# Second MLP product: staggered weight switch-over, stepwise raw weight preparation, and an earlier hand-over between the two MLP phases

A Trainium2 kernel in Tile, reviewed for correctness before it was run.

## The reference

~~~python
import math
import jax, jax.numpy as jnp
from jax import lax
import numpy as np
D_MODEL = 1024
BATCH = 1
SEQ = 2048
DEPTH = 1
GRID_W = 64
CTX_LEN = 256
D_HYENA = 512
D_GLA = D_MODEL - D_HYENA
GLA_HEADS = 4
GLA_DK = D_GLA // 2
GLA_DV = D_GLA
GLA_HEAD_DK = GLA_DK // GLA_HEADS
GLA_HEAD_DV = GLA_DV // GLA_HEADS
GATE_RANK = 16
GATE_NORMALIZER = 16.0
GLA_CHUNK = 64
SHORT_CONV = 3
FILTER_EMB = 33
FILTER_BANDS = (FILTER_EMB - 1) // 2
FILTER_HIDDEN = 64
FAST_DECAY_PCT = 0.3
SLOW_DECAY_PCT = 1.5
DECAY_TARGET = 1e-2
D_FF = 4 * D_MODEL
EPS = 1e-6
PROJ_WIDTHS = (3 * D_HYENA, GLA_DK, GLA_DK, GLA_DV, GLA_DV, GATE_RANK, GATE_RANK)
PROJ_SPLITS = tuple(int(s) for s in np.cumsum(PROJ_WIDTHS)[:-1])
N_IN = sum(PROJ_WIDTHS)
kernel_name = 'hybrid_hyena_gla_prefix_dit'
def _rms_norm(x, g):
    xf = x.astype(jnp.float32)
    y = xf * lax.rsqrt(jnp.mean(xf * xf, axis=-1, keepdims=True) + EPS)
    return (y * g.astype(jnp.float32)).astype(x.dtype)
def _sq_relu_mlp(h, w1, w2):
    return jnp.square(jax.nn.relu(h @ w1)) @ w2
def _short_conv(u, w, b):
    t = u.shape[-2]
    pad = SHORT_CONV // 2
    up = jnp.pad(u, [(0, 0)] * (u.ndim - 2) + [(pad, pad), (0, 0)])
    out = b
    for j in range(SHORT_CONV):
        out = out + w[j] * up[..., j:j + t, :]
    return out
def _hyena_spectrum(length, w1, b1, w2, b2, w3, b3, freq, wout):
    f32 = jnp.float32
    t = jnp.linspace(0.0, 1.0, length, dtype=f32)[:, None]
    w = 2.0 * math.pi * jnp.arange(length, dtype=f32) / length
    f = jnp.linspace(1e-4, FILTER_BANDS - 1, FILTER_BANDS, dtype=f32)
    ang = w[:, None] * f[None, :]
    z = jnp.concatenate([t, jnp.cos(ang), -jnp.sin(ang)], axis=-1)
    fr = freq.astype(f32)
    hdn = jnp.sin(fr * (z @ w1.astype(f32) + b1.astype(f32)))
    hdn = jnp.sin(fr * (hdn @ w2.astype(f32) + b2.astype(f32)))
    hdn = jnp.sin(fr * (hdn @ w3.astype(f32) + b3.astype(f32)))
    h = (hdn @ wout.astype(f32)).reshape(length, 2, D_HYENA)
    min_decay = math.log(DECAY_TARGET) / SLOW_DECAY_PCT
    max_decay = math.log(DECAY_TARGET) / FAST_DECAY_PCT
    deltas = jnp.abs(jnp.linspace(min_decay, max_decay, D_HYENA, dtype=f32))
    h = h * jnp.exp(-t * deltas)[:, None, :]
    kern = jnp.concatenate([h[:, 0], jnp.zeros((1, D_HYENA), f32), h[:0:-1, 1]], axis=0)
    kern = kern * lax.rsqrt(jnp.sum(kern * kern, axis=0, keepdims=True) + EPS)
    return jnp.fft.rfft(kern, axis=0)
def _long_conv(u, spec, bias):
    length = u.shape[1]
    uf = u.astype(jnp.float32)
    y = jnp.fft.irfft(jnp.fft.rfft(uf, n=2 * length, axis=1) * spec, n=2 * length, axis=1)[:, :length]
    return (y + uf * bias.astype(jnp.float32)).astype(u.dtype)
def _hyena_gate_conv(u, spec, bias):
    x0, x1, v = jnp.split(u, 3, axis=-1)
    return x0 * _long_conv(x1 * v, spec, bias)
def _to_heads(z, n_heads):
    b, t, w = z.shape
    return z.reshape(b, t, n_heads, w // n_heads).transpose(0, 2, 1, 3)
def _log_gate(gr, w, b):
    lg = jax.nn.log_sigmoid(gr.astype(jnp.float32) @ w.astype(jnp.float32) + b.astype(jnp.float32))
    return _to_heads(lg / GATE_NORMALIZER, GLA_HEADS)
def _gla_chunked(q, k, v, lg, s0):
    bsz, nh, t, dk = q.shape
    dv = v.shape[-1]
    n = t // GLA_CHUNK
    q = q.reshape(bsz, nh, n, GLA_CHUNK, dk)
    k = k.reshape(bsz, nh, n, GLA_CHUNK, dk)
    lg = lg.reshape(bsz, nh, n, GLA_CHUNK, dk)
    v = v.reshape(bsz, nh, n, GLA_CHUNK, dv)
    b = jnp.cumsum(lg, axis=3)
    b_last = b[:, :, :, -1:, :]
    q_in = q * jnp.exp(b)
    k_in = k * jnp.exp(-b)
    k_end = k * jnp.exp(b_last - b)
    mask = jnp.tril(jnp.ones((GLA_CHUNK, GLA_CHUNK), dtype=bool))
    att = jnp.where(mask, jnp.einsum('bhncd,bhnsd->bhncs', q_in, k_in), 0.0)
    o_intra = jnp.einsum('bhncs,bhnse->bhnce', att, v)
    ds = jnp.einsum('bhnsd,bhnse->nbhde', k_end, v)
    decay = jnp.moveaxis(jnp.exp(b_last[:, :, :, 0, :]), 2, 0)
    def step(s, inp):
        d, dsn = inp
        return d[..., None] * s + dsn, s
    s_final, s_start = lax.scan(step, s0, (decay, ds))
    o_inter = jnp.einsum('bhncd,nbhde->bhnce', q_in, s_start)
    return (o_intra + o_inter).reshape(bsz, nh, t, dv), s_final
def _gla_final_state(k, v, lg):
    b = jnp.cumsum(lg, axis=2)
    return jnp.einsum('bhtd,bhte->bhde', k * jnp.exp(b[:, :, -1:] - b), v)
def _rev(a):
    return jnp.flip(a, axis=2)
def _gla_bidir(q, k, v, lg_f, lg_b, s_f0, s_b0):
    o_f, s_f = _gla_chunked(q, k, v, lg_f, s_f0)
    o_b, s_b = _gla_chunked(_rev(q), _rev(k), _rev(v), _rev(lg_b), s_b0)
    return o_f + _rev(o_b), s_f, s_b
def _gla_heads(q, k, v):
    f32 = jnp.float32
    qh = _to_heads(q.astype(f32), GLA_HEADS) * (GLA_HEAD_DK ** -0.5)
    return qh, _to_heads(k.astype(f32), GLA_HEADS), _to_heads(v.astype(f32), GLA_HEADS)
def _gla_output(o, og, g_norm):
    on = o * lax.rsqrt(jnp.mean(o * o, axis=-1, keepdims=True) + EPS) * g_norm.astype(jnp.float32)
    bsz, _, t, _ = o.shape
    y = on.transpose(0, 2, 1, 3).reshape(bsz, t, GLA_DV)
    return (y * jax.nn.silu(og.astype(jnp.float32))).astype(og.dtype)
def setup_inputs(seed: int = 0) -> dict:
    key = jax.random.key(seed)
    ks = jax.random.split(key, 29)
    D = D_MODEL
    L = DEPTH
    def nrm(i, shape, scale):
        return scale * jax.random.normal(ks[i], shape, jnp.float32)
    return {
        'x': nrm(0, (BATCH, SEQ, D), 1.0),
        'c': nrm(1, (BATCH, D), 1.0),
        'ctx': nrm(2, (BATCH, CTX_LEN, D), 1.0),
        'c_ctx': nrm(3, (D,), 1.0),
        'w_ada': nrm(4, (L, D, 6 * D), 0.5 * D ** -0.5),
        'b_ada': nrm(5, (L, 6 * D), 0.02),
        'norm_mix': 1.0 + nrm(6, (L, D), 0.05),
        'norm_mlp': 1.0 + nrm(7, (L, D), 0.05),
        'w_in': nrm(8, (L, D, N_IN), D ** -0.5),
        'conv_w': nrm(9, (L, SHORT_CONV, 3 * D_HYENA), SHORT_CONV ** -0.5),
        'conv_b': nrm(10, (L, 3 * D_HYENA), 0.02),
        'filt_w1': nrm(11, (L, FILTER_EMB, FILTER_HIDDEN), FILTER_EMB ** -0.5),
        'filt_b1': nrm(12, (L, FILTER_HIDDEN), 0.1),
        'filt_w2': nrm(13, (L, FILTER_HIDDEN, FILTER_HIDDEN), FILTER_HIDDEN ** -0.5),
        'filt_b2': nrm(14, (L, FILTER_HIDDEN), 0.1),
        'filt_w3': nrm(15, (L, FILTER_HIDDEN, FILTER_HIDDEN), FILTER_HIDDEN ** -0.5),
        'filt_b3': nrm(16, (L, FILTER_HIDDEN), 0.1),
        'filt_freq': 1.0 + nrm(17, (L, FILTER_HIDDEN), 0.1),
        'filt_wout': nrm(18, (L, FILTER_HIDDEN, 2 * D_HYENA), FILTER_HIDDEN ** -0.5),
        'hyena_bias': nrm(19, (L, D_HYENA), 0.5),
        'gk_w_fwd': nrm(20, (L, GATE_RANK, GLA_DK), GATE_RANK ** -0.5),
        'gk_b_fwd': nrm(21, (L, GLA_DK), 0.1),
        'gk_w_bwd': nrm(22, (L, GATE_RANK, GLA_DK), GATE_RANK ** -0.5),
        'gk_b_bwd': nrm(23, (L, GLA_DK), 0.1),
        'gla_norm': 1.0 + nrm(24, (L, GLA_HEAD_DV), 0.05),
        'w_out': nrm(25, (L, D, D), D ** -0.5),
        'w_mlp1': nrm(26, (L, D, D_FF), D ** -0.5),
        'w_mlp2': nrm(27, (L, D_FF, D), D_FF ** -0.5),
        'norm_final': 1.0 + nrm(28, (D,), 0.05),
    }
def reference(x, c, ctx, c_ctx, w_ada, b_ada, norm_mix, norm_mlp, w_in, conv_w, conv_b,
              filt_w1, filt_b1, filt_w2, filt_b2, filt_w3, filt_b3, filt_freq, filt_wout,
              hyena_bias, gk_w_fwd, gk_b_fwd, gk_w_bwd, gk_b_bwd, gla_norm, w_out,
              w_mlp1, w_mlp2, norm_final):
    bsz, seq, _ = x.shape
    rows = seq // GRID_W
    ctx_len = ctx.shape[1]
    for l in range(DEPTH):
        last = l == DEPTH - 1
        filt = (filt_w1[l], filt_b1[l], filt_w2[l], filt_b2[l], filt_w3[l], filt_b3[l], filt_freq[l], filt_wout[l])
        mod = jax.nn.silu(c) @ w_ada[l] + b_ada[l]
        mod_c = jax.nn.silu(c_ctx) @ w_ada[l] + b_ada[l]
        sh1, sc1, g1, sh2, sc2, g2 = jnp.split(mod[:, None, :], 6, axis=-1)
        csh1, csc1, cg1, csh2, csc2, cg2 = jnp.split(mod_c, 6)
        h_lat = _rms_norm(x, norm_mix[l]) * (1.0 + sc1) + sh1
        h_ctx = _rms_norm(ctx, norm_mix[l]) * (1.0 + csc1) + csh1
        hy_l, q_l, k_l, v_l, og_l, gf_l, gb_l = jnp.split(h_lat @ w_in[l], PROJ_SPLITS, axis=-1)
        hy_c, q_c, k_c, v_c, og_c, gf_c, gb_c = jnp.split(h_ctx @ w_in[l], PROJ_SPLITS, axis=-1)
        qh_c, kh_c, vh_c = _gla_heads(q_c, k_c, v_c)
        lgf_c = _log_gate(gf_c, gk_w_fwd[l], gk_b_fwd[l])
        lgb_c = _log_gate(gb_c, gk_w_bwd[l], gk_b_bwd[l])
        if last:
            s_f = _gla_final_state(kh_c, vh_c, lgf_c)
            s_b = _gla_final_state(_rev(kh_c), _rev(vh_c), _rev(lgb_c))
        else:
            zeros = jnp.zeros((bsz, GLA_HEADS, GLA_HEAD_DK, GLA_HEAD_DV), jnp.float32)
            o_c, s_f, s_b = _gla_bidir(qh_c, kh_c, vh_c, lgf_c, lgb_c, zeros, zeros)
        qh_l, kh_l, vh_l = _gla_heads(q_l, k_l, v_l)
        lgf_l = _log_gate(gf_l, gk_w_fwd[l], gk_b_fwd[l])
        lgb_l = _log_gate(gb_l, gk_w_bwd[l], gk_b_bwd[l])
        o_l, _, _ = _gla_bidir(qh_l, kh_l, vh_l, lgf_l, lgb_l, s_f, s_b)
        y_gla_l = _gla_output(o_l, og_l, gla_norm[l])
        u_l = _short_conv(hy_l.reshape(bsz, rows, GRID_W, 3 * D_HYENA), conv_w[l], conv_b[l])
        u_l = u_l.reshape(bsz, seq, 3 * D_HYENA)
        y_hy_l = _hyena_gate_conv(u_l, _hyena_spectrum(seq, *filt), hyena_bias[l])
        x = x + g1 * (jnp.concatenate([y_hy_l, y_gla_l], axis=-1) @ w_out[l])
        h2 = _rms_norm(x, norm_mlp[l]) * (1.0 + sc2) + sh2
        x = x + g2 * _sq_relu_mlp(h2, w_mlp1[l], w_mlp2[l])
        if not last:
            u_c = _short_conv(hy_c, conv_w[l], conv_b[l])
            y_hy_c = _hyena_gate_conv(u_c, _hyena_spectrum(ctx_len, *filt), hyena_bias[l])
            y_gla_c = _gla_output(o_c, og_c, gla_norm[l])
            ctx = ctx + cg1 * (jnp.concatenate([y_hy_c, y_gla_c], axis=-1) @ w_out[l])
            h2c = _rms_norm(ctx, norm_mlp[l]) * (1.0 + csc2) + csh2
            ctx = ctx + cg2 * _sq_relu_mlp(h2c, w_mlp1[l], w_mlp2[l])
    return _rms_norm(x, norm_final)
_drawn_inputs = setup_inputs
def setup_inputs(seed=0):
    import zlib
    import numpy as np
    out = dict(_drawn_inputs(seed))
    spreads = {}
    factors = {'ctx': 6.812,
     'c_ctx': 8.0,
     'conv_b': 3.144,
     'gk_w_fwd': 3.499,
     'gk_b_fwd': 8.0,
     'gk_w_bwd': 3.904,
     'gk_b_bwd': 8.0,
     'gla_norm': 8.0,
     'norm_mlp': 3.457}
    for name, (base, spread) in spreads.items():
        noise = np.random.default_rng([zlib.crc32(name.encode()), seed]).standard_normal(out[name].shape)
        drawn = base * np.exp(spread * noise) if base else spread * noise
        out[name] = __import__('jax').numpy.asarray(drawn.astype(out[name].dtype))
    for name, factor in factors.items():
        out[name] = (out[name] * factor).astype(out[name].dtype)
    return out
~~~

## The kernel before

This version passed the check below.

Parts that the change does not touch are left out, as marked.

~~~python
import math
from contextlib import ExitStack
from itertools import islice
import numpy as np
import concourse.bass as bass
from concourse import mybir
from concourse._compat import with_exitstack
F32 = mybir.dt.float32
F32R = mybir.dt.float32r
I32 = mybir.dt.int32
AF = mybir.ActivationFunctionType
ALU = mybir.AluOpType
PSUM = bass.MemoryType.PSUM
DRAM = bass.MemoryType.DRAM
P = 128
D = 1024
T = 2048
TC = 256
KD = D // P
DH = 512
NH = 4
FF = 4096
L = 4096
EPS = 1e-6
MAGIC = 12582912.0
TWO_PI = 2.0 * math.pi
PI_LO = 3.1415925
# ... lines 28 to 105 left out
SILC, B_ADA, NMIX, NMLP, CONVW, CONVB, HB, GKB, FLT, TKC, IDC, NPRM = (
# ... lines 107 to 160 left out
W = dict(filt=14.0, n0=0.74, ms=4, m0=0.3, mpe=5, ma=1.6, mb=0.1, ctx=70.0, kern=80.0, c_norm=0.5, c_gap=5.0,
# ... lines 162 to 179 left out
def hybrid_block(ctx: ExitStack, tc, a, out, dbg=None):
# ... lines 181 to 188 left out
    def probe(name, ap):
        if dbg is not None and name in dbg:
            dma(dbg[name], ap)
    def mm3(ps, lh, ll, rh, rl, first, last):
        mm(ps, lh, rh, start=first, stop=False)
        mm(ps, lh, rl, start=False, stop=False)
        mm(ps, ll, rh, start=False, stop=last)
    def split(hi, lo, src):
        nc.scalar.copy(hi, src)
        dve.tensor_sub(lo, src, hi.bitcast(F32))
    dr = ctx.enter_context(tc.tile_pool(name="dram", bufs=1, space=DRAM))
    d_s = dr.tile([32, 128, DH], F32, name="d_s")
    d_s0 = dr.tile([1, DH], F32, name="d_s0")
    d_q = dr.tile([2, 256, T], F32, name="d_q")
    d_ki = dr.tile([2, 256, T], F32, name="d_ki")
    d_kt = dr.tile([NH, P, 16, 2, 64], F32, name="d_kt")
    d_dec = dr.tile([2, 256, 32], F32, name="d_dec")
    d_v = dr.tile([T, 512], F32, name="d_v")
    d_og = dr.tile([T, 512], F32, name="d_og")
    d_u = dr.tile([DH, T], F32, name="d_u")
    d_x0 = dr.tile([DH, T], F32, name="d_x0")
    d_yt = dr.tile([D, T], F32, name="d_yt")
    d_x1 = dr.tile([T, D], F32, name="d_x1")
    d_h2 = dr.tile([2, 4, P, 4, 512], F32, name="d_h2")
    d_g2 = dr.tile([P, D], F32, name="d_g2")
    d_m = dr.tile([2, 16, P, 4, 7, P], F32, name="d_m")
    psp = ctx.enter_context(tc.tile_pool(name="psp", bufs=8, space=PSUM))
    def pt(name="ps"):
        return psp.tile([P, 512], F32, tag="ps", bufs=8, name=name)
    def sb(name, side="left", stack=ctx):
        return stack.enter_context(tc.tile_pool(name=name, bufs=1, side=side, reuse_waits="tile"))
    cp = sb("const")
    cp.tile([P, 112], F32, name="pad")
    prm = cp.tile([P, NPRM], F32, name="prm")
    dma(prm[:], a["prm"])
    ident = prm[:, IDC:IDC + P]
    mhalf = cp.tile([P, 8], F32, name="mhalf")
    gps.memset(mhalf[:], -0.5)
    ones = cp.tile([P, P], F32, name="ones")
    gps.memset(ones[:], 1.0)
    sil = cp.tile([P, 16], F32, name="sil")
    mod = cp.tile([P, 16, 2], F32, name="mod")
    scl = cp.tile([P, 2, 8], F32, name="scl")
    mod2 = cp.tile([P, 32], F32, name="mod2")
    scl2 = cp.tile([P, 8], F32, name="scl2")
    normc = cp.tile([P, 4], F32, name="normc")
    s0 = cp.tile([P, NH, P], F32, name="s0")
    ua = cp.tile([P, 256], F32, name="ua")
    iy = cp.tile([P, 64], F32, name="iy")
    def rstd_of(pool, ss, n, scale, tag):
        v = pool.tile([P, n], F32, tag=tag, bufs=4, name=tag)
# ... lines 240 to 246 left out
    def ht_block(pool):
        return [pool.tile([P, KD, 512], F32R, tag=t, bufs=1, name=t) for t in ("hth", "htl")]
    def load_w(src):
        n = src.shape[-1]
        hi, lo = (wp.tile([P, KD * 264], F32R, tag=t, bufs=2, name=t)[:, 0:KD * n].rearrange("p (k n) -> p k n", k=KD)
                  for t in ("whi", "wlo"))
        for h in range(2):
            raw = wp.tile([P, 4 * 272], F32, tag="raw", bufs=1, name="raw")
# ... lines 255 to 259 left out
    gw = wp.tile([P, 2, 256], F32, name="gw")
    def gate_chain(pool, d, j, z, n, mask):
        b = prm[:, GKB + 2 * d + j:GKB + 2 * d + j + 1]
        t1 = pool.tile([P, n], F32, tag="gt1", bufs=2, name="gt1")
        lg = pool.tile([P, n], F32, tag="glg", bufs=2, name="glg")
# ... lines 265 to 274 left out
    def norm_in(src, nt, junk):
        xs = []
        for i in range(nt):
            xt = sp.tile([P, D], F32, tag="xt", bufs=4, name="xt")
            dma(xt[:], src[i * P:(i + 1) * P, :])
            ss = sp.tile([P, 1], F32, tag="ss", bufs=4, name="ss")
# ... lines 281 to 285 left out
    def norm_out(xs, hi, lo, s):
        n = len(xs) * P
        for k in range(KD):
# ... lines 289 to 291 left out
            tt = sp.tile([P, 512], F32, tag="tt", bufs=2, name="tt")
# ... lines 293 to 299 left out
    with ExitStack() as ek:
        xp = sb("xp", stack=ek)
        kp = sb("kp", side="right", stack=ek)
        g = kp.tile([P, T], F32, name="g")
        fpk = kp.tile([P, 1536], F32, name="fpk")
        dma(fpk[:, 0:384], a["fpk"][:, 0:384])
        wo, ka, nd = fpk[:, 384:896], fpk[:, 896:1024], fpk[:, 1024:1536]
        sqa = kp.tile([P, 512], F32, name="sqa")
        def kt_(tag, name):
            return kp.tile([P, DH], F32, tag=tag, bufs=2, name=name)
        zrow = kp.tile([1, 256], F32, name="zrow")
        gps.memset(zrow[:], 0.0)
        fb = kp.tile([P, 4], F32, name="fb")
# ... lines 313 to 318 left out
        def load_zt():
            zt = kp.tile([66, T], F32, tag="za0", bufs=1, name="zt")
# ... lines 321 to 343 left out
        def load_ada(j, tag):
            wt = wp.tile([P, KD * 264], F32R, tag=tag, bufs=2, name="wada")
# ... lines 346 to 349 left out
        def mod_pe(js):
            for j in js:
# ... lines 352 to 357 left out
                mr = kp.tile([2, 256], F32, tag="mr", bufs=2, name="mr")
# ... lines 359 to 362 left out
        def mod_dve(js):
            for j in js:
                wf = load_ada(j, "wlo")
                for s in range(2):
                    ac = xp.tile([P, TC], F32, tag="ke", bufs=2, name="ac")[:]
# ... lines 368 to 396 left out
        def context_steps():
# ... lines 398 to 404 left out
            hch = xp.tile([P, KD, TC], F32R, name="hch")
            hcl = xp.tile([P, KD, TC], F32R, name="hcl")
# ... lines 407 to 409 left out
            vc = xp.tile([P, 2, 512], F32, name="vc")
            gc = xp.tile([P, 2, 32], F32, name="gc")
# ... lines 412 to 426 left out
            gct = xp.tile([32, TC], F32, name="gct")
# ... lines 428 to 431 left out
            one_m = xp.tile([P, TC], F32, name="one_m")
            gps.memset(one_m[:], 1.0)
            kts = xp.tile([P, 2, 2, 2, P], F32, name="kts")
            kc = xp.tile([P, 2, TC], F32, name="kc")
# ... lines 436 to 449 left out
            def c2(t):
                j, d = divmod(t, 2)
                bb = cs_[t]
                ke = xp.tile([P, TC], F32, tag="ke", bufs=2, name="ke")
# ... lines 454 to 477 left out
        def kernel_steps():
            for hc in range(2):
                cs = slice(hc * 256, (hc + 1) * 256)
                zk = [kp.tile([P, 64, 64], F32, tag=f"za{i}", bufs=1, name=f"zk{i}") for i in range(2)]
                st = {}
                def gen(t):
# ... lines 484 to 500 left out
                    st[t] = kn
                def first(t):
                    kn = st.pop(t)
                    p2 = pt("pk")
# ... lines 505 to 508 left out
                    for i in range(2):
                        z4 = zk[i][:].rearrange("p w (a r) -> p w a r", r=32)
                        (nc.scalar.copy if i else dve.tensor_copy)(
                            z4[:, :, :, 2 * t:2 * t + 2],
                            p2[:, i * 256:(i + 1) * 256].rearrange("p (s a w) -> p w a s", s=2, a=2))
                yield from staged(16, gen, first, w=W["k_gen"])
                pn = pt("pn")
                for i in range(2):
# ... lines 517 to 519 left out
                sqs = kp.tile([P, 2], F32, tag="sqs", bufs=2, name="sqs")
# ... lines 521 to 524 left out
                tap = kp.tile([P, 4], F32, tag="tap", bufs=2, name="tap")
# ... lines 526 to 545 left out
                def second(t):
# ... lines 547 to 549 left out
                    for s in range(2):
                        q = (kk + s) % 4
                        mm(pu[:, s * 256:(s + 1) * 256], dff[:, q * P:(q + 1) * P], zt[:, s * 256:(s + 1) * 256],
                           start=True, stop=True)
                    ks = kt_("kb", "ks")
                    nc.scalar.copy(ks[:], pu[:])
                    k3 = ks[:].rearrange("p (k c) -> p k c", k=2)
# ... lines 557 to 563 left out
                yield from staged(16, fetch, turn, second, w=W["k_turn"])
        run((kernel_steps(), W["kern"]), (context_steps(), W["ctx"]))
    probe("s0", s0[:])
    probe("normc", normc[:])
    eb1 = ctx.enter_context(ExitStack())
    hpb, hpc = sb("htb", side="right", stack=eb1), sb("htc", stack=e1)
    hts.append(ht_block(hpb))
    ap = sb("ap", stack=e1)
    gnb = ap.tile([P, NH, P], F32, name="gnb")
    for h in range(NH):
        dma(gnb[:, h, :], a["gla_norm"].partition_broadcast(P))
    gnf = gnb[:].rearrange("p h n -> p (h n)")
    gt = ap.tile([P, 512], F32, name="gt")
    dma(ua[:], a["dft_u"])
    dma(iy[:], a["dft_y"])
    rst = ap.tile([P, 512], F32, name="rst")
    dma(rst[:], a["reset"])
    def token_major(grp, w, tbs):
        c0 = 264 * grp
        hi, lo = w
        vn = max(0, min(264, 512 - c0))
        on = min(1024 - c0, 264) - vn
        o0 = max(0, c0 - 512)
        for tb in tbs:
            if grp == 3:
                gs = ap.tile([P, 4, 32], F32, tag="gs", bufs=2, name="gs")
            for i in range(4):
                pp = pt("pv")
                ts = slice(i * P, (i + 1) * P)
                for k in range(KD):
                    mm3(pp[:, 0:264], hts[tb][0][:, k, ts], hts[tb][1][:, k, ts], hi[:, k, :], lo[:, k, :],
                        k == 0, k == KD - 1)
                rows = slice(tb * 512 + i * P, tb * 512 + (i + 1) * P)
                st = ap.tile([P, 512], F32, tag=("gt1", "glg")[i % 2], bufs=2, name="st")
                if vn:
                    dve.tensor_copy(st[:, 0:vn], pp[:, 0:vn])
                    dma(d_v[rows, c0:c0 + vn], st[:, 0:vn])
                if on:
                    act(st[:, vn:vn + on], pp[:, vn:vn + on], AF.Silu)
                    gps.tensor_mul(st[:, vn:vn + on], st[:, vn:vn + on], gnf[:, o0:o0 + on])
                    dma(d_og[rows, o0:o0 + on], st[:, vn:vn + on])
                if grp == 3:
                    dve.tensor_copy(gs[:, i, :], pp[:, 232:264])
# ... lines 607 to 612 left out
    def mod_block(j):
        ac = ap.tile([P, P], F32, tag="mac", bufs=2, name="mac")
        for h in range(2):
            wt = ap.tile([P, 4, P], F32, tag="mwt", bufs=2, name="mwt")
# ... lines 617 to 625 left out
        dve.tensor_add(mod2[:, j:j + 1], pm[:, 0:1], prm[:, B_ADA + 16 + j:B_ADA + 17 + j])
    def wide(ps, wh, wl, c0, tb):
        for k in range(KD):
            mm3(ps[:], wh[:, k, c0:c0 + P], wl[:, k, c0:c0 + P], hts[tb][0][:, k, :], hts[tb][1][:, k, :],
                k == 0, k == KD - 1)
    def gates(tbs):
# ... lines 632 to 634 left out
        def chain(t):
            j, tb = steps[t]
            rows = slice(j * P, (j + 1) * P)
            gr = slice(tb * 32, (tb + 1) * 32)
            for d in range(2):
                pz = pt("pz")
                mm(pz[:], gw[gr, d, rows], gt[gr, :], start=True, stop=True, tile_position=(tb * 32, 0))
                bb = gate_chain(ap, d, j, pz[:], 512, rst[:])
                eb = ap.tile([P, 512], F32, tag="eb", bufs=4, name="eb")
                en = ap.tile([P, 512], F32, tag="en", bufs=4, name="en")
                ed = ap.tile([P, 512], F32, tag="ed", bufs=4, name="ed")
# ... lines 646 to 652 left out
                dc = ap.tile([P, 8], F32, tag="dc", bufs=2, name="dc")
                gps.tensor_copy(dc[:], eb[:].rearrange("p (n c) -> p n c", c=64)[:, :, e0_])
                dma(d_dec[d, rows, tb * 8:(tb + 1) * 8], dc[:])
                es[t, d] = (eb, en, ed)
        def main(t):
            j, tb = steps[t]
            rows, cols = slice(j * P, (j + 1) * P), slice(tb * 512, (tb + 1) * 512)
            if j not in ws:
                ws[j] = load_w(a["wi_qk"][j])
# ... lines 662 to 664 left out
            for d in range(2):
# ... lines 666 to 668 left out
                dve.tensor_mul(ed[:], ed[:], pk[:])
                dma(d_q[d, rows, cols], eb[:])
                dma(d_ki[d, rows, cols], en[:])
        def turn(t):
            j, tb = steps[t]
            kt = [ap.tile([P, 4, 2, 64], F32, tag="glg", bufs=2, name="kt") for h in range(2)]
# ... lines 675 to 681 left out
            for h in range(2):
                dma(d_kt[2 * j + h, :, 4 * tb:4 * tb + 4], kt[h][:])
        run((staged(len(steps), chain, main, turn), 1))
    def conv(ps, ct, dst):
        w = lambda j: prm[:, CONVW + 12 * j + ct:CONVW + 12 * j + ct + 1]
        act(dst[:], ps[:], AF.Identity, bias=prm[:, CONVB + ct:CONVB + ct + 1], scale=w(1))
        o3 = dst[:].rearrange("p (n c) -> p n c", c=64)
# ... lines 689 to 693 left out
    def hyena_in(i, tbs):
        xvh, xvl = load_w(a["wi_xv"][i])
        x0h, x0l = load_w(a["wi_x0"][i])
        for tb in tbs:
            cv = []
            for h_, l_, c0, ct in ((xvh, xvl, 0, 4 + i), (xvh, xvl, P, 8 + i), (x0h, x0l, 0, i)):
                ps = pt("ph")
                wide(ps, h_, l_, c0, tb)
                cc = ap.tile([P, 512], F32, tag=("eb", "en", "ed")[len(cv)], bufs=4, name="cv")
                conv(ps, ct, cc)
                cv.append(cc)
            rows, cols = slice(i * P, (i + 1) * P), slice(tb * 512, (tb + 1) * 512)
            u, v_, x0 = cv
            gps.tensor_mul(u[:], u[:], v_[:])
            dma(d_u[rows, cols], u[:])
            gps.tensor_scalar(x0[:], x0[:], normc[:, i:i + 1], None, op0=ALU.mult)
            dma(d_x0[rows, cols], x0[:])
            for j in (2 * (4 * i + tb), 2 * (4 * i + tb) + 1):
                mod_block(j)
    ef = ctx.enter_context(ExitStack())
    heads, ucs = {}, []
    gpool = lambda h: gp if h % 2 else pre
    def load_kv(h, part=None):
        if part != 1:
            kt = pre.tile([P, 16, 2, 64], F32, tag="kt", bufs=1, name="kt")
            dma(kt[:], d_kt[h])
            heads[h, "kt"] = kt
        if part != 0:
            vv = gpool(h).tile([P, 16, P], F32, tag="vv", bufs=1, name="vv")
            dma(vv[:], d_v[:, h * P:(h + 1) * P].rearrange("(b p) e -> p b e", p=P))
            heads[h, "kv"] = (heads[h, "kt"], vv)
    def load_u(ct):
        uc = pre.tile([P, T], F32, tag="uc", bufs=2, name="uc")
        dma(uc[:], d_u[ct * P:(ct + 1) * P, :])
        return uc
    def new_block(tb, pool):
        hts.append(ht_block(pool))
        return norm_in(a["x"][tb * 512:(tb + 1) * 512, :], 4, flat(hts[tb][0]))
    for half in range(2):
        t0, t1 = tbs = (2 * half, 2 * half + 1)
# ... lines 734 to 747 left out
        for i in range(4):
            hyena_in(i, tbs)
            if half == 1 and i == 0:
                load_kv(0)
            if half == 1 and i >= 1 and i < 3:
                ucs.append(load_u(i - 1))
        if half == 0:
            xs0 = new_block(3, hpa)
            eb1.close()
            pre = sb("pre", side="right", stack=ef)
    dve.scalar_tensor_tensor(scl2[:], mod2[:, 16:24], 1.0, prm[:, NMLP:NMLP + 8], op0=ALU.add, op1=ALU.mult)
    probe("mod2", mod2[:])
    e1.close()
    eg = ctx.enter_context(ExitStack())
    gp = sb("gp", stack=eg)
    fp = sb("fp", side="right", stack=ef)
    def ft(tag, bufs, name):
        return fp.tile([P, 512], F32, tag=tag, bufs=bufs, name=name)
    def conv_steps():
        for hc in range(2):
            cs = slice(hc * 256, (hc + 1) * 256)
            za, st = [], {}
            for i in range(2):
                if hc:
                    ucs[i] = load_u(2 + i)
                za.append(fp.tile([P, 64, 64], F32, tag="za", bufs=2, name="za"))
            def ua1(t):
                i, r4 = divmod(t, 4)
                pp = pt("pa")
                for s in range(4):
# ... lines 778 to 781 left out
            def ua2(t):
                i, r4 = divmod(t, 4)
                ut = st.pop(t)
                z4 = za[i][:].rearrange("p w (q r) -> p w q r", r=16)
# ... lines 786 to 846 left out
            for i in range(2):
                ct = 2 * hc + i
                if i:
                    x0 = pre.tile([P, T], F32, tag="uc", bufs=2, name="x0")
                else:
                    x0 = fp.tile([P, T], F32, tag="x0", bufs=1, name="x0")
                dma(x0[:], d_x0[ct * P:(ct + 1) * P, :])
                xws.append(x0)
            def y1(t):
                i, h = divmod(t, 8)
                pz = pt("py")
                zf = za[i][:].rearrange("p w n -> p (w n)")
# ... lines 859 to 863 left out
            def y2(t):
                i, h = divmod(t, 8)
                ct = 2 * hc + i
                zt = st.pop(t)
# ... lines 868 to 877 left out
                if h == 7:
                    put_out(d_yt[ct * P:(ct + 1) * P, :], x0[:])
            yield from staged(16, y1, y2, w=W["y"])
    ew = ctx.enter_context(ExitStack())
    def load_wo(k):
        raw = rawp.tile([P, D], F32, tag="raw", bufs=2, name="raw")
        dma(raw[:], a["w_out"][k * P:(k + 1) * P, :])
        split(woh[k // 4][:, k % 4, :], wol[k // 4][:, k % 4, :], raw[:])
    ys = {}
    def load_y(t, a_):
        yt = yop.tile([P, 4, P], F32, tag=f"yt{a_}", bufs=2, name="yt")
        dma(yt[:], d_yt[a_ * DH:(a_ + 1) * DH, t * P:(t + 1) * P].rearrange("(k p) t -> p k t", p=P))
        yh = yop.tile([P, 4, P], F32R, tag=f"yh{a_}", bufs=2, name="yh")
        yl = yop.tile([P, 4, P], F32R, tag=f"yl{a_}", bufs=2, name="yl")
        split(yh[:], yl[:], yt[:])
        ys[t, a_] = (yh, yl)
    def proj_half(t, a_):
# ... lines 895 to 903 left out
    am = gp.tile([P, 2, 512], I32, name="am")
    dma(am[:], a["attm"])
    az = [gp.tile([P, 512], F32, name=f"az{d}") for d in range(2)]
    for d in range(2):
        gps.memset(az[d][:], 0.0)
    def load_q(h, part=None):
        hr = slice(h * 64, (h + 1) * 64)
        if part != 1:
            dc = gp.tile([P, 32], F32, tag="dc", bufs=2, name="dc")
            qi = gp.tile([P, T], F32, tag="qi", bufs=2, name="qi")
            heads[h, "d"] = (qi, dc)
        if part != 0:
            ki = gp.tile([P, T], F32, tag="ki", bufs=1, name="ki")
# ... lines 917 to 924 left out
    def states(h):
        kt, vv = heads[h, "kv"]
        qi, ki, dc = heads[h, "q"]
        ss = gp.tile([P, 32, P], F32, tag="ss", bufs=2, name="ss")
# ... lines 929 to 954 left out
    def weights(h, b8):
# ... lines 956 to 966 left out
        at = gp.tile([P, 512], F32, tag="at", bufs=2, name="at")
        gps.tensor_add(at[:], az[0][:], az[1][:])
        heads[h, b8] = at
    def load_og(h, q):
        og = gp.tile([P, 4, P], F32, tag="og", bufs=4, name="og")
        dma(og[:], d_og[q * DH:(q + 1) * DH, h * P:(h + 1) * P].rearrange("(b p) e -> p b e", p=P))
        heads[h, "og", q] = og
    def outputs(h, q):
# ... lines 975 to 981 left out
        def o_(i, c_):
            return po[c_ * 64:(c_ + 1) * 64, i * P:(i + 1) * P]
        for i in range(4):
            for c_ in range(2):
# ... lines 986 to 992 left out
        oq = gp.tile([P, 512], F32, tag="oq", bufs=2, name="oq")
        act(oq[:], po[:], AF.Square)
        ms = gp.tile([P, 4], F32, tag="ms", bufs=2, name="ms")
# ... lines 996 to 1000 left out
        heads[h, "o", q] = oq
        if q < 3 or h + 1 < NH:
            load_og(h + (q + 1) // 4, (q + 1) % 4)
    def back(h, q):
# ... lines 1005 to 1008 left out
        yg = gp.tile([P, 512], F32, tag="yg", bufs=2, name="yg")
        nc.scalar.copy(yg[:], pp[:])
        put_out(d_yt[DH + h * P:DH + (h + 1) * P, q * 512:(q + 1) * 512], yg[:])
    def attention_steps(hs):
        last = (hs[0] - 1, 3) if hs[0] else None
# ... lines 1014 to 1018 left out
        for h in hs:
            for q in range(4):
                if q == W["sq"] and h + 1 < NH:
                    yield from states(h + 1)
                outputs(h, q)
                if q < 2 and h + 1 < NH:
                    (load_kv, load_q)[q](h + 1, 0)
                yield W["outs"]
                if last:
                    back(*last)
                    yield W["back"]
                if q < 2 and h + 1 < NH:
                    (load_kv, load_q)[q](h + 1, 1)
                last = (h, q)
                if q >= 2 and h + 1 < NH:
                    weights(h + 1, q - 2)
                    yield W["wts"]
    load_q(0)
    run((conv_steps(), W["conv"]), (attention_steps((0, 1, 2)), W["att"], W["start"]))
    ef.close()
    eq = ctx.enter_context(ExitStack())
    bq = sb("bq", side="right", stack=eq)
    woh, wol = ([bq.tile([P, 4, D], F32R, tag=f"{t}{i}", bufs=1, name=n) for i in (1, 2)]
                for t, n in (("bh", "woh"), ("bl", "wol")))
    yop = sb("yop", side="right", stack=ew)
    with ExitStack() as er:
        rawp = sb("rawp", side="right", stack=er)
        def load_wos():
            for k in range(KD):
# ... lines 1048 to 1055 left out
    probe("yt", d_yt[:])
    eg.close()
    em = ctx.enter_context(ExitStack())
    rp = [sb("rp0", stack=em), sb("rp1", stack=em)]
    wm = sb("wm", stack=em)
    e2 = ctx.enter_context(ExitStack())
    bp = [sb("bp0", stack=e2), bq, bq]
    nraw = [0]
    bops = {}
    def raw_tile():
        pool = rp[nraw[0] % len(rp)]
        nraw[0] += 1
        return pool.tile([P, 5, 512], F32, tag="raw", bufs=1, name="raw")
    PR = {1: (0, 0), 2: (1, 1), 3: (6, 2), 4: (2, 6), 5: (4, 4), 6: (5, 5), 7: (3, 3)}
    ORDER = (1, 2, 6, 5, 7, 4, 3)
    PLACE = (0, 1, 2, 3, 4, 0, 1)
    def fill_raw(tb, kp, eng):
# ... lines 1073 to 1075 left out
        eng.tensor_sub(r[:, 3, :], r[:, 2, :], r[:, 3, :])
        return r
    def sum_b(r, m, eng):
        if m == 1:
            eng.tensor_sub(r[:, 0, :], r[:, 2, :], r[:, 4, :])
        elif m == 2:
            eng.tensor_sub(r[:, 1, :], r[:, 1, :], r[:, 0, :])
    def fill_split(kp, r):
        pool = bp[kp]
        hi = pool.tile([P, 7, 512], F32R, tag=f"bh{kp}", bufs=1, name="bh")
        lo = pool.tile([P, 7, 512], F32R, tag=f"bl{kp}", bufs=1, name="bl")
        for m in ORDER:
            j = PR[m][1]
            split(hi[:, j, :], lo[:, j, :], r[:, PLACE[j], :])
            sum_b(r, m, dve)
        bops[kp] = (hi, lo)
    def w_raw(n):
        r = raw_tile()
        dma(r[:, 0:4, :], a["w1"][n])
        gps.tensor_tensor(r[:, 4, :], r[:, 3, :], r[:, 2, :], op=ALU.add)
        gps.tensor_sub(r[:, 3, :], r[:, 0, :], r[:, 3, :])
        return r
    def w_split(r, m):
        j = PR[m][0]
        hi = wm.tile([P, 512], F32R, tag=f"wh{j}", bufs=1, name="wh")
        lo = wm.tile([P, 512], F32R, tag=f"wl{j}", bufs=1, name="wl")
        split(hi[:], lo[:], r[:, PLACE[j], :])
        if m == 1:
            gps.tensor_sub(r[:, 0, :], r[:, 4, :], r[:, 0, :])
        elif m == 2:
            gps.tensor_sub(r[:, 1, :], r[:, 1, :], r[:, 0, :])
        return hi, lo
    with ExitStack() as eo:
        op = sb("op", stack=eo)
        g1b = op.tile([P, D], F32, name="g1b")
        def gate_rows(dst, pool, c0, tag):
            for h in range(2):
                pp = pt()
                for k in range(4):
                    dg = pool.tile([P, P], F32, tag=tag, bufs=2, name="dg")[:]
# ... lines 1116 to 1119 left out
        def proj(t):
            t0 = t * P
            if t > 1 and t < 15:
                load_y(t, 0)
            if t == 14:
                load_y(15, 0)
            load_y(t, 1)
            xt = op.tile([P, D], F32, tag="xt", bufs=2, name="xt")
            dma(xt[:], a["x"][t0:t0 + P, :])
            if t > 1 and t < 15:
                proj_half(t, 0)
            if t == 14:
# ... lines 1132 to 1137 left out
            x1 = op.tile([P, D], F32, tag="x1", bufs=5, name="x1")
# ... lines 1139 to 1142 left out
            ss = op.tile([P, 1], F32, tag="ss", bufs=2, name="ss")
# ... lines 1144 to 1148 left out
        def h2_step(n=1):
            while n and pend:
                h2_out(*pend.pop(0))
                n -= 1
        def h2_out(t, kp):
            tb, p = divmod(t // 2, 4)
            pp = pt()
            for o, (i, k) in enumerate(((0, kp), (0, kp + 4), (1, kp + 4), (1, kp))):
                tr(pp[:, o * P:(o + 1) * P], xs[t - 1 + i][:, k * P:(k + 1) * P], ident)
            tt = op.tile([P, 512], F32, tag="tt", bufs=2, name="tt")
# ... lines 1159 to 1162 left out
        for t in range(16):
            proj(t)
            if t > 1 and t % 2 == 0:
                pend.extend((t - 1, kp) for kp in range(4))
            h2_step()
# ... lines 1168 to 1172 left out
                raw1 = fill_raw(0, 1, dve)
        raw2 = fill_raw(0, 2, dve)
        fill_split(2, raw2)
        pend.extend((15, kp) for kp in range(4))
        h2_step(9)
        ew.close()
    bp.append(sb("bp3", side="right", stack=e2))
    probe("x1", d_x1[:])
    us = sb("us", stack=e2)
    g2b = us.tile([P, D], F32, name="g2b")
    def prod(ps, w, m, kp, start, stop):
        hi, lo = w[m]
        bh, bl = bops[kp]
        j = PR[m][1]
        sl = slice(kp * P, (kp + 1) * P)
        for i, (x_, y_) in enumerate(((hi, bh), (hi, bl), (lo, bh))):
            mm(ps[:], x_[:, sl], y_[:, j, :], start=start and i == 0, stop=stop and i == 2, skip_group_check=True)
    def full(ps, w, m, start):
        for kp in range(4):
            prod(ps, w, m, kp, start and kp == 0, kp == 3)
    def keep(ps, tag):
        t = us.tile([P, 512], F32, tag=tag, bufs=2, name=tag)
        nc.scalar.copy(t[:], ps[:])
        return t
    cs_ = {}
    def put(n, tb, i, j, src, add=None):
        tag, bufs = ("c0", 2) if i == j == 0 else ("c1", 2) if i == j else ("c", 5)
        c = us.tile([P, 512], F32, tag=tag, bufs=bufs, name="c")
        if add is None:
            act(c[:], src[:], AF.Relu)
        else:
            dve.tensor_add(c[:], src[:], add[:])
            act(c[:], c[:], AF.Relu)
        act(c[:], c[:], AF.Square)
        cs_[n, i, j] = c
        if (i, j) != (0, 1):
            store(n, tb, {(0, 0): 0, (1, 0): 1, (1, 1): 2}[i, j], c)
            return
        s1, s2, s4 = (us.tile([P, 512], F32, tag="c", bufs=5, name=m) for m in ("s1", "s2", "s4"))
        eng = dve if tb and n < 1 else gps
        eng.tensor_tensor(s1[:], c[:], cs_[n, 1, 1][:], op=ALU.add)
        eng.tensor_sub(s2[:], s1[:], cs_[n, 0, 0][:])
        dve.tensor_sub(c[:], cs_[n, 0, 0][:], c[:])
        dve.tensor_sub(s4[:], cs_[n, 1, 0][:], s2[:])
        for slot, t in ((3, c), (4, s1), (5, s2), (6, s4)):
            store(n, tb, slot, t)
    def store(n, tb, slot, c):
        (put_out if tb and n < 1 else dma)(d_m[tb, n, :, :, slot, :], c[:].rearrange("p (q t) -> p q t", q=4))
    def unit_first(w, n, tb):
        ps = {m: pt() for m in ORDER}
        for kp in range(4):
            if kp:
                if tb and kp == 1:
                    fill_split(1, raws.pop(0))
                elif tb or kp == 3:
                    fill_split(kp, fill_raw(tb, kp, dve))
            for m in ORDER:
# ... lines 1230 to 1232 left out
        u2 = us.tile([P, 512], F32, tag="u2", bufs=2, name="u2")
        dve.tensor_add(u2[:], ps[6][:], p1[:])
        u3 = us.tile([P, 512], F32, tag="u3", bufs=2, name="u3")
# ... lines 1236 to 1239 left out
        dve.tensor_add(u2[:], ps[3][:], u2[:])
        put(n, tb, 0, 1, u2, p5)
    w2s, w2r = {}, {}
    def w2_raw(n):
        r = w2r[n] = raw_tile()
        dma(r[:, 0:4, :], a["w2"][n])
        for q in range(4):
            gps.tensor_mul(r[:, q, :], r[:, q, :], g2b[:, (q // 2) * 512:(q // 2 + 1) * 512])
        gps.tensor_sub(r[:, 4, :], r[:, 3, :], r[:, 0, :])
        gps.tensor_sub(r[:, 3, :], r[:, 2, :], r[:, 3, :])
    def w2_split(g, m, kbs):
        for kb in kbs:
            r, j, k = w2r[2 * g + kb], PR[m][1], PR[m][0]
            pool, th, tl = (mf, f"vh{k}", f"vl{k}") if kb else (wm, f"wh{k}", f"wl{k}")
            hi = pool.tile([P, 512], F32R, tag=th, bufs=1, name="wh")
            lo = pool.tile([P, 512], F32R, tag=tl, bufs=1, name="wl")
            split(hi[:], lo[:], r[:, PLACE[j], :])
            sum_b(r, m, gps)
            w2s[m, kb] = (hi, lo)
    raws = []
    rw = {}
    for tb in range(2):
        late = None
        ns = range(16) if tb == 0 else range(15, -1, -1)
        if tb:
# ... lines 1265 to 1267 left out
        wops = {m: w_split(rw[ns[1]], m) for m in ORDER}
        for at in range(1, 16):
            n = ns[at]
            w, nxt = wops, {}
            x, y = pt(), pt()
            r, rn = rw[n], None
            first = lambda m: w2_split(0, m, (0,)) if tb and at == 15 else None
            if at < 15:
                rn = rw[ns[at + 1]] = w_raw(ns[at + 1])
            elif tb == 0:
                raws.append(fill_raw(1, 0, gps))
            else:
                w2_raw(0)
            if at == 2 and tb == 0:
                gate_rows(g2b, us, 24, "p1")
                dma(d_g2[:], g2b[:])
            full(x, w, 1, True)
            p1 = keep(x, "p1")
            first(1)
            if rn is not None:
                nxt[1] = w_split(rn, 1)
            if late:
# ... lines 1290 to 1294 left out
            put(n, tb, 0, 0, z, p1)
            first(2)
            if rn is not None:
                nxt[2] = w_split(rn, 2)
            if late:
                late[1]()
            if at > 1:
                w[3] = w_split(r, 3)
            if at == 15 and tb == 0:
                raws.append(fill_raw(1, 1, gps))
            elif at == 15:
                w2_raw(1)
            full(x, w, 6, False)
            u2 = keep(x, "u2")
            first(6)
            if rn is not None:
                nxt[6] = w_split(rn, 6)
            full(y, w, 5, True)
            first(5)
            if rn is not None:
                nxt[5] = w_split(rn, 5)
            full(x, w, 7, False)
            u3 = keep(x, "u3")
            put(n, tb, 1, 1, y, u3)
            first(7)
            if rn is not None:
                nxt[7] = w_split(rn, 7)
            def late4(n=n, x=x, w=w, tb=tb):
                full(x, w, 4, False)
                put(n, tb, 1, 0, x)
            def late3(n=n, y=y, w=w, u2=u2, tb=tb):
                full(y, w, 3, False)
                put(n, tb, 0, 1, y, u2)
            late = (late4, late3)
            if nxt:
                wops = nxt
        late[0]()
        late[1]()
    e2.close()
    eq.close()
    mf = sb("mf", stack=em)
    w2s, uts, ops = w2s, {}, {}
    un = [(g, t) for g in range(8) for t in range(8)]
    def load_u(at):
        g, t = un[at]
        uts[at] = mf.tile([P, 2, 7, P], F32, tag="ur", bufs=2, name="ur")
        dma(uts[at][:], d_m[t // 4, 2 * g:2 * g + 2, :, t % 4].rearrange("k f s t -> f k s t"))
    def split_u(at, m):
        hi, lo = (mf.tile([P, 2, P], F32R, tag=f"{t}{m}", bufs=1, name=t) for t in ("uh", "ul"))
        src = uts[at][:, :, PR[m][0], :]
        nc.scalar.copy(hi[:], src)
        (gps if at else dve).tensor_sub(lo[:], src, hi[:].bitcast(F32))
        ops[at, m] = (hi, lo)
    load_u(0)
    for m in ORDER[:5]:
        split_u(0, m)
        w2_split(0, m, (1,))
    load_u(1)
    acc = [mf.tile([P, D], F32, name=f"acc{t}") for t in range(16)]
    nf = mf.tile([P, D], F32, name="nf")
    dma(nf[:], a["norm_final"].partition_broadcast(P))
    g2b = mf.tile([P, D], F32, name="g2b")
    dma(g2b[:], d_g2[:])
    def full2(ps, at, m, start):
        hi, lo = ops.pop((at, m))
        for kb in range(2):
            wh, wl = w2s[m, kb]
            for i, (x_, y_) in enumerate(((hi, wh), (hi, wl), (lo, wh))):
                mm(ps[:], x_[:, kb, :], y_[:], start=start and kb + i == 0, stop=kb == 1 and i == 2,
                   skip_group_check=True)
    def more(ps, t, i, j):
        ac = acc[2 * t + i][:, j * 512:(j + 1) * 512]
        dve.tensor_add(ac, ac, ps[:])
    def refill(at, m):
        if at < len(un):
            if un[at][1] == 0:
                w2_split(un[at][0], m, (0, 1))
            split_u(at, m)
    def squares(t):
        rs_ = []
        for i in range(2):
            ss = mf.tile([P, 4], F32, tag="ss", bufs=4, name="ss")
            for j in range(2):
                tmp = mf.tile([P, 512], F32, tag="tmp", bufs=4, name="tmp")
                act(tmp[:], acc[2 * t + i][:, j * 512:(j + 1) * 512], AF.Square, accum_out=ss[:, j:j + 1])
            gps.tensor_add(ss[:, 2:3], ss[:, 0:1], ss[:, 1:2])
            rs_.append(rstd_of(mf, ss[:, 2:3], 1, 1.0 / D, "mrs"))
        return rs_
    def finish(t, rs_):
        for i in range(2):
            x2, tile = acc[2 * t + i], 2 * t + i
            dve.scalar_tensor_tensor(x2[:], x2[:], rs_[i][:], nf[:], op0=ALU.mult, op1=ALU.mult)
            dma(out[tile * P:(tile + 1) * P, :], x2[:])
    late = None
    for at, (g, t) in enumerate(un):
        if g == 0:
            for i in range(2):
                dma(acc[2 * t + i][:], d_x1[(2 * t + i) * P:(2 * t + i + 1) * P, :])
        if t == 1 and g < 7:
            for kb in range(2):
                w2_raw(2 * g + 2 + kb)
        x, y = pt(), pt()
        full2(x, at, 1, True)
        more(x, t, 0, 0)
        refill(at + 1, 1)
        z = pt()
        full2(z, at, 2, True)
# ... lines 1402 to 1406 left out
        full2(x, at, 6, False)
        more(x, t, 0, 1)
        refill(at + 1, 6)
        if late:
            late[1]()
        refill(at, 3)
        rs_ = squares(t - 1) if g == 7 and t else None
        full2(y, at, 5, True)
        more(y, t, 1, 1)
        refill(at + 1, 5)
        full2(x, at, 7, False)
        more(x, t, 1, 1)
        refill(at + 1, 7)
        if rs_:
            finish(t - 1, rs_)
        if at + 2 < len(un):
            load_u(at + 2)
        def late4(at=at, x=x, t=t):
            full2(x, at, 4, False)
            more(x, t, 1, 0)
        def late3(at=at, y=y, t=t):
            full2(y, at, 3, False)
            more(y, t, 0, 1)
# ... lines 1430 to 1433 left out
def kernel(**inputs):
# ... lines 1435 to 1439 left out
    for name, v in layout(inputs).items():
        arrays[f"in_{name}_dram"] = v
        args[name] = nc.dram_tensor(f"in_{name}_dram", v.shape, mybir.dt.from_np(v.dtype), kind="ExternalInput").ap()
    o = nc.dram_tensor("out_0_dram", (1, T, D), F32, kind="ExternalOutput").ap()
    with _tile.TileContext(nc) as tc:
        hybrid_block(tc, args, o[0])
    r = _run(nc, [arrays], core_ids=[0])
    return r.results[0]["out_0_dram"]
~~~

## The change

The change smooths the second MLP matmul. The odd hidden row of each pair now switches four units after the even one (`rows(at)`), so only one set of W2 operands is rebuilt at a time. `w2_raw` becomes a generator that spreads one weight load, gate scaling and operand differences over four units. The last output stores of the first phase are held back behind the first two loads of the second phase, and a right-side pool `uu` takes the streamed activations so that they can start before the left side is freed.

~~~diff
--- before.py
+++ after.py
@@ -1175,9 +1175,10 @@
         fill_split(2, raw2)
         pend.extend((15, kp) for kp in range(4))
         h2_step(9)
         ew.close()
-    bp.append(sb("bp3", side="right", stack=e2))
+    e3 = ctx.enter_context(ExitStack())
+    bp.append(sb("bp3", side="right", stack=e3))
     probe("x1", d_x1[:])
     us = sb("us", stack=e2)
     g2b = us.tile([P, D], F32, name="g2b")
     def prod(ps, w, m, kp, start, stop):
@@ -1193,9 +1194,9 @@
     def keep(ps, tag):
         t = us.tile([P, 512], F32, tag=tag, bufs=2, name=tag)
         nc.scalar.copy(t[:], ps[:])
         return t
-    cs_ = {}
+    cs_, held = {}, None
     def put(n, tb, i, j, src, add=None):
         tag, bufs = ("c0", 2) if i == j == 0 else ("c1", 2) if i == j else ("c", 5)
         c = us.tile([P, 512], F32, tag=tag, bufs=bufs, name="c")
         if add is None:
@@ -1216,9 +1217,13 @@
         dve.tensor_sub(s4[:], cs_[n, 1, 0][:], s2[:])
         for slot, t in ((3, c), (4, s1), (5, s2), (6, s4)):
             store(n, tb, slot, t)
     def store(n, tb, slot, c):
-        (put_out if tb and n < 1 else dma)(d_m[tb, n, :, :, slot, :], c[:].rearrange("p (q t) -> p q t", q=4))
+        step = lambda: dma(d_m[tb, n, :, :, slot, :], c[:].rearrange("p (q t) -> p q t", q=4))
+        if held is None:
+            step()
+        else:
+            held.append(step)
     def unit_first(w, n, tb):
         ps = {m: pt() for m in ORDER}
         for kp in range(4):
             if kp:
@@ -1242,21 +1247,24 @@
     w2s, w2r = {}, {}
     def w2_raw(n):
         r = w2r[n] = raw_tile()
         dma(r[:, 0:4, :], a["w2"][n])
+        yield
         for q in range(4):
             gps.tensor_mul(r[:, q, :], r[:, q, :], g2b[:, (q // 2) * 512:(q // 2 + 1) * 512])
+            if q % 2:
+                yield
         gps.tensor_sub(r[:, 4, :], r[:, 3, :], r[:, 0, :])
         gps.tensor_sub(r[:, 3, :], r[:, 2, :], r[:, 3, :])
-    def w2_split(g, m, kbs):
-        for kb in kbs:
-            r, j, k = w2r[2 * g + kb], PR[m][1], PR[m][0]
-            pool, th, tl = (mf, f"vh{k}", f"vl{k}") if kb else (wm, f"wh{k}", f"wl{k}")
-            hi = pool.tile([P, 512], F32R, tag=th, bufs=1, name="wh")
-            lo = pool.tile([P, 512], F32R, tag=tl, bufs=1, name="wl")
-            split(hi[:], lo[:], r[:, PLACE[j], :])
-            sum_b(r, m, gps)
-            w2s[m, kb] = (hi, lo)
+    def w2_split(n, m):
+        kb = n % 2
+        r, j, k = w2r[n], PR[m][1], PR[m][0]
+        pool, th, tl = (mf, f"vh{k}", f"vl{k}") if kb else (wm, f"wh{k}", f"wl{k}")
+        hi = pool.tile([P, 512], F32R, tag=th, bufs=1, name="wh")
+        lo = pool.tile([P, 512], F32R, tag=tl, bufs=1, name="wl")
+        split(hi[:], lo[:], r[:, PLACE[j], :])
+        sum_b(r, m, gps)
+        w2s[m, kb] = (hi, lo)
     raws = []
     rw = {}
     for tb in range(2):
         late = None
@@ -1270,15 +1278,16 @@
             n = ns[at]
             w, nxt = wops, {}
             x, y = pt(), pt()
             r, rn = rw[n], None
-            first = lambda m: w2_split(0, m, (0,)) if tb and at == 15 else None
+            first = lambda m: w2_split(0, m) if tb and at == 15 else None
             if at < 15:
                 rn = rw[ns[at + 1]] = w_raw(ns[at + 1])
             elif tb == 0:
                 raws.append(fill_raw(1, 0, gps))
             else:
-                w2_raw(0)
+                for _ in w2_raw(0):
+                    pass
             if at == 2 and tb == 0:
                 gate_rows(g2b, us, 24, "p1")
                 dma(d_g2[:], g2b[:])
             full(x, w, 1, True)
@@ -1302,9 +1311,10 @@
                 w[3] = w_split(r, 3)
             if at == 15 and tb == 0:
                 raws.append(fill_raw(1, 1, gps))
             elif at == 15:
-                w2_raw(1)
+                for _ in w2_raw(1):
+                    pass
             full(x, w, 6, False)
             u2 = keep(x, "u2")
             first(6)
             if rn is not None:
@@ -1327,30 +1337,39 @@
                 put(n, tb, 0, 1, y, u2)
             late = (late4, late3)
             if nxt:
                 wops = nxt
+        if tb:
+            held = []
         late[0]()
         late[1]()
-    e2.close()
+    e3.close()
     eq.close()
-    mf = sb("mf", stack=em)
-    w2s, uts, ops = w2s, {}, {}
-    un = [(g, t) for g in range(8) for t in range(8)]
+    uu = sb("uu", side="right", stack=em)
+    uts, ops = {}, {}
+    NU = 64
+    def rows(at):
+        return 2 * (at // 8), 2 * ((at + 4) // 8 % 8) + 1
     def load_u(at):
-        g, t = un[at]
-        uts[at] = mf.tile([P, 2, 7, P], F32, tag="ur", bufs=2, name="ur")
-        dma(uts[at][:], d_m[t // 4, 2 * g:2 * g + 2, :, t % 4].rearrange("k f s t -> f k s t"))
+        t = at % 8
+        uts[at] = uu.tile([P, 2, 7, P], F32, tag="ur", bufs=2, name="ur")
+        for kb, n in enumerate(rows(at)):
+            dma(uts[at][:, kb], d_m[t // 4, n, :, t % 4])
     def split_u(at, m):
-        hi, lo = (mf.tile([P, 2, P], F32R, tag=f"{t}{m}", bufs=1, name=t) for t in ("uh", "ul"))
+        hi, lo = (uu.tile([P, 2, P], F32R, tag=f"{t}{m}", bufs=1, name=t) for t in ("uh", "ul"))
         src = uts[at][:, :, PR[m][0], :]
         nc.scalar.copy(hi[:], src)
         (gps if at else dve).tensor_sub(lo[:], src, hi[:].bitcast(F32))
         ops[at, m] = (hi, lo)
     load_u(0)
+    load_u(1)
+    for step in held:
+        step()
+    e2.close()
+    mf = sb("mf", stack=em)
     for m in ORDER[:5]:
         split_u(0, m)
-        w2_split(0, m, (1,))
-    load_u(1)
+        w2_split(1, m)
     acc = [mf.tile([P, D], F32, name=f"acc{t}") for t in range(16)]
     nf = mf.tile([P, D], F32, name="nf")
     dma(nf[:], a["norm_final"].partition_broadcast(P))
     g2b = mf.tile([P, D], F32, name="g2b")
@@ -1365,11 +1384,12 @@
     def more(ps, t, i, j):
         ac = acc[2 * t + i][:, j * 512:(j + 1) * 512]
         dve.tensor_add(ac, ac, ps[:])
     def refill(at, m):
-        if at < len(un):
-            if un[at][1] == 0:
-                w2_split(un[at][0], m, (0, 1))
+        if at < NU:
+            for kb, n in enumerate(rows(at)):
+                if at % 8 == 4 * kb or at == 0:
+                    w2_split(n, m)
             split_u(at, m)
     def squares(t):
         rs_ = []
         for i in range(2):
@@ -1385,15 +1405,14 @@
             x2, tile = acc[2 * t + i], 2 * t + i
             dve.scalar_tensor_tensor(x2[:], x2[:], rs_[i][:], nf[:], op0=ALU.mult, op1=ALU.mult)
             dma(out[tile * P:(tile + 1) * P, :], x2[:])
     late = None
-    for at, (g, t) in enumerate(un):
+    prep = iter(())
+    for at in range(NU):
+        g, t = divmod(at, 8)
         if g == 0:
             for i in range(2):
                 dma(acc[2 * t + i][:], d_x1[(2 * t + i) * P:(2 * t + i + 1) * P, :])
-        if t == 1 and g < 7:
-            for kb in range(2):
-                w2_raw(2 * g + 2 + kb)
         x, y = pt(), pt()
         full2(x, at, 1, True)
         more(x, t, 0, 0)
         refill(at + 1, 1)
@@ -1409,8 +1428,13 @@
         refill(at + 1, 6)
         if late:
             late[1]()
         refill(at, 3)
+        if at + 2 < NU:
+            load_u(at + 2)
+        if at % 4 == 0 and at + 4 < NU:
+            prep = w2_raw(rows(at + 4)[at // 4 % 2 ^ 1])
+        next(prep, None)
         rs_ = squares(t - 1) if g == 7 and t else None
         full2(y, at, 5, True)
         more(y, t, 1, 1)
         refill(at + 1, 5)
@@ -1418,10 +1442,8 @@
         more(x, t, 1, 1)
         refill(at + 1, 7)
         if rs_:
             finish(t - 1, rs_)
-        if at + 2 < len(un):
-            load_u(at + 2)
         def late4(at=at, x=x, t=t):
             full2(x, at, 4, False)
             more(x, t, 1, 0)
         def late3(at=at, y=y, t=t):
~~~

## The check

The check is the build for the chip, then a run in the instruction-level simulator with its race detector on. The run must end, and the outputs must be finite and agree with the reference within bounds. The ways it can end:

A. it passes
B. a data race: two accesses to the same memory (SBUF, PSUM or DRAM) that nothing orders, a PSUM bank conflict among them
C. a semaphore race: a wait that different increments can meet, or an increment or clear that is not ordered with a wait and can change what the wait sees
D. deadlock or hang: instructions wait on each other for ever, whether the build finds the cycle, the simulator stops, or the run times out
E. NaN or inf turns up in an output or on the way
F. wrong values: finite, but they differ from the reference by more than the check allows
G. a read of memory that was never written or still holds another tile's data, or an access out of bounds
H. the build refuses the kernel: no space, an operand or instruction that the hardware rules do not allow, or a check of the builder such as low-precision accumulation
I. the chip stops the program with an error

## The review, before the run

**Row coverage.** `rows(at)` gives even row 2g. The odd row is 2g+1 for t<4 and 2(g+1)+1 mod 16 for t>=4. Over g=0..7, t<4 sees 1,3,…,15 and t>=4 sees 3,…,15,1. Each accumulator gets every row once, and U and W2 use the same pair. Safe.

**Which raw is prepared.** `rows(at + 4)[at // 4 % 2 ^ 1]` gives row 3 at unit 0, 2 at 4, 5 at 8, and so on to row 1 at 56. Each is the row that switches four units later. Safe.

**Raw slots.** The two `rp` pools alternate, one buffer each. Row 3 takes row 0's slot. Row 0's last reader is `w2_split(0, 3)` in `refill(0, 3)`, issued just before. Row 5 takes row 3's slot at unit 8, after `refill(4, 3)`. No slot cycle.

**Operand tiles.** `vh`/`vl` have one buffer each. `full2(x, 3, 1)` is issued before `refill(4, 1)`, and the late products run in the next unit. Their position relative to `refill(at, 4)` is in omitted, unchanged lines. Safe.

**`ur`.** Two buffers. `load_u(at + 2)` now follows `refill(at, 3)`, the last reader of unit `at`'s tile. The slice `d_m[t // 4, n, :, t % 4]` is [P, 7, P], matching `uts[at][:, kb]`. Safe.

**Held stores.** `held = []` comes before the last `late` pair. It retains one `c` from (1,0), plus c, s1, s2 and s4 from (0,1): five tiles of tag `c` with `bufs=5`. All are stored before `e2.close()`. Units 0 and 1 read `d_m[0, …]` while the held stores write `d_m[1, 0]`. Safe.

**Pools and space.** On the right, `bp3` closes, then `bq`, then `uu` opens. On the left, `us` and `bp0` close before `mf`. `uu` is about 28 KiB taken out of `mf`, so the total is unchanged.

**Generator timing, the least trusted place.** `w2_raw` yields after the DMA, after q=1 and after q=3. The two subtractions run on the fourth `next`. For row 3:
- unit 0: DMA into `r[:, 0:4, :]`
- unit 1: scale slots 0 and 1
- unit 2: scale slots 2 and 3
- unit 3: write `r[:, 4, :]`, then `r[:, 3, :]`

In unit 3, `next(prep, None)` stands after `refill(at, 3)`. By then that unit has already issued `refill(4, 1)`, `refill(4, 2)` and `refill(4, 6)`. Since 4 % 8 == 4, `refill(4, 1)` calls `w2_split(3, 1)`.

That call splits slot 0, which is ready. It then runs `sum_b`: `eng.tensor_sub(r[:, 0, :], r[:, 2, :], r[:, 4, :])`. Slot 4 of this tile has no writer yet, because the DMA covers only slots 0 to 3 and the write of slot 4 is issued later in unit 3.

Tile derives dependencies from issue order, so it makes the later write wait for this read, not the reverse. The sequence is ordered, so it is neither a race nor a deadlock.

The slot was last filled by row 0's raw tile in the same pool, whose `r[:, 4, :]` was written. The bytes read therefore still belong to an earlier tile, which the simulator refuses. They are not virgin NaN memory.

Even if the read were allowed, the values would be wrong. Slot 0 would be built from the old slot 4 and feed products 6 and, through slot 1, 4. The late `r[:, 4, :] = r3 - r0` would then use the overwritten r0 for product 5. The same happens in units 7, 11, …, 59.

The two uses in phase one are safe because `for _ in w2_raw(0): pass` drains the generator completely. In the old code `w2_raw` also ran to completion at t == 1, well before the splits. The preparation must end one unit earlier, or its step must come before `refill(at + 1, 1)`.

Chances: A 4%, B 2%, C 1%, D 3%, E 3%, F 7%, G 77%, H 2%, I 1%.

Forecast: G

## The result

The version read memory that it had not written, or went out of bounds.

~~~text
RuntimeError: Attempt to read data for sbuf tensor raw_17581 (id: 2272) accessed memory that's potentially conflicting with
  - raw_17229 (line 1068, id: 2182)
~~~

## The repair

A later version passed the same check. Against the failing version:

~~~diff
--- before.py
+++ after.py
@@ -1245,19 +1245,19 @@
         dve.tensor_add(u2[:], ps[3][:], u2[:])
         put(n, tb, 0, 1, u2, p5)
     w2s, w2r = {}, {}
     def w2_raw(n):
         r = w2r[n] = raw_tile()
         dma(r[:, 0:4, :], a["w2"][n])
         yield
         for q in range(4):
             gps.tensor_mul(r[:, q, :], r[:, q, :], g2b[:, (q // 2) * 512:(q // 2 + 1) * 512])
-            if q % 2:
+            if q == 1:
                 yield
         gps.tensor_sub(r[:, 4, :], r[:, 3, :], r[:, 0, :])
         gps.tensor_sub(r[:, 3, :], r[:, 2, :], r[:, 3, :])
     def w2_split(n, m):
         kb = n % 2
         r, j, k = w2r[n], PR[m][1], PR[m][0]
         pool, th, tl = (mf, f"vh{k}", f"vl{k}") if kb else (wm, f"wh{k}", f"wl{k}")
         hi = pool.tile([P, 512], F32R, tag=th, bufs=1, name="wh")
         lo = pool.tile([P, 512], F32R, tag=tl, bufs=1, name="wl")
~~~

## Why

The fault is in the timing of the generator `w2_raw`. In the failing version it yields three times: after the DMA, after q=1 and after q=3, because of `if q % 2: yield`. The two subtractions come after the third yield, so they need a fourth `next`.

Each unit makes one such call, `next(prep, None)`, after `refill(at, 3)`. The first preparation starts at unit 0, for row 3, and runs as follows:

- Unit 0: the tile is taken and `dma(r[:, 0:4, :], a["w2"][n])` is issued. Slot 4 is not covered.
- Unit 1: slots 0 and 1 are scaled.
- Unit 2: slots 2 and 3 are scaled.
- Unit 3: slot 4 is written by `gps.tensor_sub(r[:, 4, :], r[:, 3, :], r[:, 0, :])`, then slot 3 is rewritten.

The consumer comes earlier in unit 3. `refill(at + 1, 1)` is `refill(4, 1)`. `rows(4)` is (0, 3) and 4 % 8 equals 4 * 1, so `w2_split(3, 1)` runs. Its `sum_b` issues `eng.tensor_sub(r[:, 0, :], r[:, 2, :], r[:, 4, :])`, and the tile's slot 4 has no write issued before that.

Dependencies follow the order in which the code issues work, so the later write is made to wait for this read. The read is ordered but comes too soon, which is why the result is neither a race nor a deadlock.

The two raw pools have one buffer each and alternate. Row 3's tile therefore takes the slot of row 0's tile, whose slot 4 had been filled. Those bytes still belong to the older tile, and the simulator refuses the read. Counting back from the printed marker for lines 1073 to 1075, line 1068 is `return pool.tile([P, 5, 512], F32, tag="raw", bufs=1, name="raw")`. The holder that the message names is thus a tile from `raw_tile()`.

The repair is one line: `if q == 1:` in place of `if q % 2:`. The yield after q=3 is gone, so the third `next`, in unit 2, scales slots 2 and 3 and also performs both subtractions. The call in unit 3 finds the generator exhausted and returns `None`. Slot 4 is written one unit before `w2_split(3, 1)` reads it, and the same shift applies to all fifteen preparations, started at units 0, 4, …, 56.

This cures the fault and does more than silence the check: the operand is now computed from the right data, and the later version passed, values included. Nothing else differs in the repair. The staggered rows, the held stores, the pool `uu` and the earlier `load_u(at + 2)` stayed as they were.

The message names neither the instruction nor the loop trip. That the first refused read is the one in unit 3 rests on the code: among the printed uses of the raw tiles in this phase, it is the first read of slot 4 issued before its write. The run stopped there, so the repetitions in units 7, 11, …, 59 were not run.

## On a chip

It would do harm: by the code, the subtraction would use the older tile's leftover slot 4, and the late slot-4 write would read slot 0 already overwritten, so the W2 operands for products 6, 4 and 5 and the output would be finite but wrong. This rests on the code alone and was not run on a chip.

## The review in hindsight

The review was right in letter and in cause. The deciding step was to count the `next` calls against the units: it saw that "The two subtractions run on the fourth `next`" and that "In unit 3, `next(prep, None)` stands after `refill(at, 3)`", behind `refill(4, 1)`. It then followed `w2_split(3, 1)` into `sum_b` and found slot 4 without a writer.

Two further steps separated G from its neighbours. Issue order makes the late write wait for the early read, which ruled out a race and a deadlock. The pool slot had been filled by an earlier raw tile, whose bytes they still were, which pointed to a refused read.

The first of its two proposed remedies, "The preparation must end one unit earlier", is what the repair does; the other was not run. The later pass also bears out its clearance of the held stores, the `ur` tiles and the pool space. No real flaw shows.

## What to carry to other kernels

When a preparation that used to run to completion is cut into steps by `yield`, count the resumptions: n yields need n+1 calls of `next`, and the code after the last yield runs only on the last of them. Place that last call against the first consumer in issue order, including its position inside the same loop trip. Check each part of the tile separately, since a DMA that fills slots 0 to 3 says nothing about slot 4. Dependency tracking orders a read and a later write just as the code issues them, so it will not repair a consumer that is issued first.
